# A change to a kernel

A Trainium2 kernel in raw Bass. Each change is traced through the code before it is run; then its result is given, and at the end why.

## The inputs

From the reference program:

~~~python
D_MODEL = 2048
BATCH = 1
SEQ = 256
DEPTH = 2
CHUNK = 64
Q_BLOCK = 128
N_MIXERS = 2
N_MLA_LAYERS = (DEPTH + 1) // 2
N_FOX_LAYERS = DEPTH // 2
MLA_HEADS = 16
MLA_Q_LORA = 512
MLA_KV_LORA = 512
MLA_NOPE_DIM = 128
MLA_ROPE_DIM = 64
MLA_V_DIM = 128
ROPE_THETA = 10000.0
FOX_HEADS = 16
FOX_HEAD_DIM = D_MODEL // FOX_HEADS
D_FF = -(-8 * D_MODEL // (3 * 256)) * 256
DEEPNORM_ALPHA = (2 * DEPTH) ** 0.25
DEEPNORM_BETA = (8 * DEPTH) ** -0.25
LN_EPS = 1e-5
RMS_EPS = 1e-6
kernel_name = "hybrid_mla_fox_deepnorm_adaln_trunk"
~~~

The reference program's inputs, by name, type and shape:

~~~text
x: float32 [1, 256, 2048]
c: float32 [1, 2048]
positions: int32 [1, 256]
ada_w: float32 [2, 2048, 12288]
ada_b: float32 [2, 12288]
ln1_g: float32 [2, 2048]
ln1_b: float32 [2, 2048]
ln2_g: float32 [2, 2048]
ln2_b: float32 [2, 2048]
ffn_w1: float32 [2, 2048, 5632]
ffn_w3: float32 [2, 2048, 5632]
ffn_w2: float32 [2, 5632, 2048]
mla_w_down: float32 [1, 2048, 1088]
mla_q_norm: float32 [1, 512]
mla_w_uq: float32 [1, 512, 3072]
mla_kv_norm: float32 [1, 512]
mla_w_uk: float32 [1, 512, 2048]
mla_w_uv: float32 [1, 512, 2048]
mla_w_o: float32 [1, 2048, 2048]
fox_w_in: float32 [1, 2048, 6160]
fox_b_f: float32 [1, 16]
fox_w_o: float32 [1, 2048, 2048]
~~~

## The kernel

This version passes the check below. Parts that the changes do not touch are left out, as marked.

~~~python
from contextlib import ExitStack
import numpy as np
import concourse.bass as bass
from concourse import mybir
F32 = mybir.dt.float32
F32R = mybir.dt.float32r
I32 = mybir.dt.int32
ALU = mybir.AluOpType
ACT = mybir.ActivationFunctionType
P = 128
D = 2048
S = 256
T = S // P
KC = D // P
LAYERS = 2
CHUNK = 64
H = 16
DH = 128
LORA = 512
ROPE = 64
RH = ROPE // 2
QH = DH + ROPE
ROPE_THETA = 10000.0
D_FF = -(-8 * D // (3 * 256)) * 256
ALPHA = (2 * LAYERS) ** 0.25
LN_EPS = 1e-5
RMS_EPS = 1e-6
MLA_SCALE = QH ** -0.5
FOX_SCALE = DH ** -0.5
MASKED = -1e30
NB = 512
UC = 2
UNIT = UC * NB
RING = 4
SHIFT = 4
MODS = 6
FF_PASSES = [6, 5]
assert sum(FF_PASSES) * NB == D_FF
U_CHUNKS = max(FF_PASSES) * NB // P
SH_A, SC_A, G_A, SH_F, SC_F, G_F = range(MODS)
FIRST_SLOTS = 6
EARLY = SC_F
EARLY_UNITS = range(24, 43, 2)
EARLY_LAG = 2
EARLY_REST = 48
POOL_PARTS = [G_A, SH_F, G_F] + [MODS + s for s in range(MODS)]
def early_chunks(unit):
    if unit in EARLY_UNITS:
        return [EARLY_UNITS.index(unit)]
    return range(len(EARLY_UNITS), KC) if unit == EARLY_REST else []
class Count:
    def __init__(self):
        self.n, self.i, self.per, self.start = 0, None, 0, 0
    def at(self, d=0):
        return self.n + d if self.i is None else self.i * self.per + (self.n + d)
    def enter(self, i, per):
        self.i, self.per, self.start = i, per, self.n
    def leave(self, times):
        assert self.n == self.start + self.per, (self.n, self.start, self.per)
        self.n, self.i = self.start + self.per * times, None
class Place:
    def __init__(self):
        self.unit, self.block, self.turn = Count(), Count(), Count()
        self.turn_act, self.step = Count(), Count()
    def all(self):
        return self.unit, self.block, self.turn, self.turn_act, self.step
def loop(eng, times, place, body, *, units=0, blocks=0, turns=0, turns_act=0, steps=0):
    with eng.Fori(0, times) as i:
        for count, per in zip(place.all(), (units, blocks, turns, turns_act, steps)):
            count.enter(i, per)
        body(i)
    for count in place.all():
        count.leave(times)
def two_pi_parts():
    left, parts = 2 * np.pi, []
    for _ in range(4):
        e = int(np.floor(np.log2(left)))
        piece = np.floor(left / 2.0 ** (e - 7)) * 2.0 ** (e - 7)
        parts.append(float(piece))
        left -= piece
    return parts + [float(np.float32(left))]
def trunk(nc, A, out):
    x_d = A["x"][0].rearrange("(t p) d -> p t d", p=P)
    out_d = out[0].rearrange("(t p) d -> p t d", p=P)
    def weight(w):
        return w.rearrange("(c p) n -> p c n", p=P)
    base = -(-nc.sbuf_base // 32) * 32
    at = [base]
    def place_at(name, shape, dt, offset):
        return nc.alloc_sbuf_tensor_at(name, shape, dt, offset=offset)
    def new(name, shape, dt=F32):
        here = at[0]
        at[0] += -(-int(np.prod(shape[1:])) * 4 // 32) * 32
        return place_at(name, shape, dt, here)
    KB = 1024
    a0 = at[0]
    hT_hi = new("hT_hi", [P, KC, S], F32R)
    hT_lo = new("hT_lo", [P, KC, S], F32R)
    mla_k = place_at("mla_k", [P, T, D], F32, a0)
    first_acc = place_at("first_acc", [P, 2, D], F32, a0)
    early_w = place_at("early_w", [P, 2, D], F32, a0 + 16 * KB)
    b0 = at[0]
    at[0] += 48 * KB
    first_w = place_at("first_w", [P, FIRST_SLOTS, D], F32, b0)
    mla_q = place_at("mla_q", [P, T, H * QH], F32, b0)
    mla_v = place_at("mla_v", [P, T, D], F32, b0 + 24 * KB)
    qlT_hi = place_at("qlT_hi", [P, 4, S], F32R, b0 + 24 * KB)
    qlT_lo = place_at("qlT_lo", [P, 4, S], F32R, b0 + 28 * KB)
    lat = place_at("lat", [P, 2, T, LORA], F32, b0 + 32 * KB)
    kvT_hi = place_at("kvT_hi", [P, 4, S], F32R, b0 + 40 * KB)
    kvT_lo = place_at("kvT_lo", [P, 4, S], F32R, b0 + 44 * KB)
    fox_qkv = place_at("fox_qkv", [P, T, 3 * D], F32, b0)
    uT_hi = place_at("uT_hi", [P, U_CHUNKS, S], F32R, b0)
    uT_lo = place_at("uT_lo", [P, U_CHUNKS, S], F32R, b0 + 24 * KB)
    c0 = at[0]
    ln_bc = new("ln_bc", [P, 2, D])
    qkT = place_at("qkT", [P, 2, 2 * S], F32, c0)
    qpT = place_at("qpT", [ROPE, 2, S], F32, c0 + 4 * KB)
    kpT = place_at("kpT", [ROPE, S], F32, c0 + 6 * KB)
    s_sb = place_at("s_sb", [P, 2, 3 * P], F32, c0 + 7 * KB)
    p_sb = place_at("p_sb", [P, 2, 3 * P], F32, c0 + 10 * KB)
    pT = place_at("pT", [P, 2, 3 * P], F32, c0 + 13 * KB)
    rope_t = place_at("rope_t", [P, 4, H, RH], F32, c0 + 8 * KB)
    rows = place_at("rows", [P, 4, P], F32, c0)
    ang = place_at("ang", [P, 6, T, RH], F32, c0 + 2 * KB)
    silu = place_at("silu", [P, T, NB], F32, c0)
    u = place_at("u", [P, T, NB], F32, c0 + 4 * KB)
    xa = new("xa", [P, T, D])
    gate = new("gate", [P, D])
    ada_acc = new("ada_acc", [P, D])
    ada_w = new("ada_w", [P, 2, D])
    raw = new("raw", [P, RING, UNIT])
    whi = new("whi", [P, RING, UNIT], F32R)
    wlo = new("wlo", [P, RING, UNIT], F32R)
    tmp = new("tmp", [P, 2, NB])
    ident = new("ident", [P, P])
    tri = new("tri", [P, S])
    mla_mask = new("mla_mask", [P, 3 * P])
    fox_mask = new("fox_mask", [P, 3 * P])
    ones = new("ones", [P, 8])
    ln_col = new("ln_col", [P, 4, LAYERS, KC])
    nrm_col = new("nrm_col", [P, 24])
    adab_col = new("adab_col", [P, LAYERS * MODS, KC])
    c_act = new("c_act", [P, KC])
    mod = new("mod", [P, LAYERS * MODS, KC])
    gcol = new("gcol", [P, 2, KC])
    stats = new("stats", [P, T, 4 * 6])
    mv = new("mv", [P, T, 2])
    ssq = new("ssq", [P, 2, T])
# ... lines 150 to 153 left out
    nmean = new("nmean", [P, 2])
    cos = new("cos", [P, T, RH])
    sin = new("sin", [P, T, RH])
    inv = new("inv", [P, RH])
    pos_i = new("pos_i", [P, T], I32)
    pos_f = new("pos_f", [P, T])
    kpe = new("kpe", [P, T, ROPE])
    bf = new("bf", [P, H])
    logf = new("logf", [P, 8, T, H])
    cumT = new("cumT", [H, 2, S])
    smax = new("smax", [P, 2, 2])
    nmax = new("nmax", [P, 2, 2])
    psums = new("psums", [P, 2, 2])
    pinv = new("pinv", [P, 2, 2])
    assert at[0] <= nc.sbuf_usable_end, (at[0], nc.sbuf_usable_end)
    with ExitStack() as ctx:
        ps = ctx.enter_context(nc.psum_tensor("ps", [P, 8, NB], F32))
        def sem(name):
            return ctx.enter_context(nc.semaphore(name))
        small_in = sem("small_in")
        x_in = sem("x_in")
        first_in = [sem(f"first_in{i}") for i in range(FIRST_SLOTS)]
        early_in = [sem(f"early_in{i}") for i in range(2)]
        raw_in = [sem(f"raw_in{i}") for i in range(RING)]
        ada_in = [sem(f"ada_in{i}") for i in range(2)]
        ln_in = sem("ln_in")
        out_done = sem("out_done")
        consts = sem("consts")
        hi_ready = sem("hi_ready")
        lo_ready = sem("lo_ready")
        units_used = sem("units_used")
        pair_read = [sem(f"pair_read{i}") for i in range(2)]
        turned = sem("turned")
        turned_act = sem("turned_act")
        turned_out = sem("turned_out")
        dve_step = sem("dve_step")
        act_step = sem("act_step")
        pool_mac = sem("pool_mac")
        pool_prod = sem("pool_prod")
        chunk_seen = sem("chunk_seen")
        first_mac = sem("first_mac")
        early_mac = sem("early_mac")
        acc_reduced = sem("acc_reduced")
        c_ready = sem("c_ready")
        angles = sem("angles")
        sincos = sem("sincos")
        ssq_ready = sem("ssq_ready")
        root_ready = sem("root_ready")
        rstd_ready = sem("rstd_ready")
# ... lines 203 to 206 left out
        norm_act = sem("norm_act")
        xa_updated = sem("xa_updated")
        q_roped = sem("q_roped")
        logf_ready = sem("logf_ready")
        logf_in = sem("logf_in")
        expf = sem("expf")
        qk_turned = sem("qk_turned")
        qk_copied = sem("qk_copied")
        qp_turned = sem("qp_turned")
        qp_copied = sem("qp_copied")
        scored = sem("scored")
        masked = sem("masked")
        max_ready = sem("max_ready")
        exp_done = sem("exp_done")
        p_turned = sem("p_turned")
        pT_copied = sem("pT_copied")
        pv_done = sem("pv_done")
        o_scaled = sem("o_scaled")
        out_ready = sem("out_ready")
        block = ctx.enter_context(nc.Block())
        n_small = 13
        n_consts = 5 + 2 + 4
        def flat(tile):
            return tile[:, :, :].rearrange("p c s -> p (c s)")
        def part_in_down(l, n):
            return l == 0 or n == 0
        def pair_uses(b, p):
            n = (b.n + 1 - p) // 2
            return n if b.i is None else b.i * (b.per // 2) + n
        def unit_loads(unit):
            n = 16 * (unit.n // RING + 1)
            return n if unit.i is None else unit.i * (16 * unit.per // RING) + n
        @block.sync
        def _(sp):
            pl = Place()
            def small(dst, src):
                sp.dma_start(dst, src).then_inc(small_in, 16)
            for r, name in enumerate(("ln1_g", "ln1_b", "ln2_g", "ln2_b")):
                small(rows[r * 32:(r + 1) * 32, 0, :], A[name].rearrange("l (c p) -> (l c) p", p=P))
            small(rows[0:KC, 1, :], A["c"].rearrange("b (c p) -> (b c) p", p=P))
            small(rows[KC:KC + 4, 1, :], A["mla_q_norm"].rearrange("b (c p) -> (b c) p", p=P))
            small(rows[KC + 4:KC + 8, 1, :], A["mla_kv_norm"].rearrange("b (c p) -> (b c) p", p=P))
            for l in range(LAYERS):
                small(rows[0:MODS * KC, 2 + l, :], A["ada_b"][l].rearrange("(c p) -> c p", p=P))
            for t in range(T):
                small(pos_i[:, t:t + 1],
                      A["positions"][0, t * P:(t + 1) * P].rearrange("(p a) -> p a", a=1))
            small(inv[:, :], A["inv_freq"].partition_broadcast(P))
            small(bf[:, :], A["fox_b_f"][0].partition_broadcast(P))
            for n in range(2 * KC):
                k, part, slot = n // 2, (SH_A, SC_A)[n % 2], n % FIRST_SLOTS
                if n >= FIRST_SLOTS:
                    sp.wait_ge(first_mac, n - FIRST_SLOTS + 1)
                sp.dma_start(first_w[:, slot, :],
                             A["ada_w"][0, k * P:(k + 1) * P, part * D:(part + 1) * D]
                             ).then_inc(first_in[slot], 16)
                if n == FIRST_SLOTS - 1:
                    sp.dma_start(xa[:, :, :], x_d).then_inc(x_in, 16)
            def load(w, chunk, col, chunks=UC, width=NB):
                s = pl.unit.n % RING
                if pl.unit.i is not None or pl.unit.n >= RING:
                    sp.wait_ge(lo_ready, pl.unit.at(1 - RING))
                dst = raw[:, s, 0:chunks * width].rearrange("p (c n) -> p c n", c=chunks)
                sp.dma_start(dst, w[:, chunk:chunk + chunks, bass.ds(col, width)]
                             ).then_inc(raw_in[s], 16)
                if pl.unit.i is None:
                    for m in early_chunks(pl.unit.n):
                        load_early(m)
                pl.unit.n += 1
            def load_early(m):
                if m < 2:
                    sp.wait_ge(units_used, 2 * KC // UC + 1)
                else:
                    sp.wait_ge(early_mac, m - 1)
                sp.dma_start(early_w[:, m % 2, :],
                             A["ada_w"][0, m * P:(m + 1) * P, EARLY * D:(EARLY + 1) * D]
                             ).then_inc(early_in[m % 2], 16)
            def load_block(w, col, chunk0, chunks):
                for c in range(0, chunks, UC):
                    load(w, chunk0 + c, col)
            def load_ln(k, names, layer):
                if k % 2 == 0:
                    sp.wait_ge(o_scaled, H * (layer + 1))
                else:
                    sp.wait_ge(units_used, pl.unit.at(SHIFT - 4 * (FF_PASSES[-1] * NB // P) // UC))
                for j, name in enumerate(names):
                    sp.dma_start(ln_bc[:, j, :], A[name][layer].partition_broadcast(P)
                                 ).then_inc(ln_in, 16)
            def load_wo(w):
                loop(sp, 2, pl, lambda i: [load_block(w, i * (2 * NB) + j * NB, 0, KC)
                                           for j in range(2)], units=2 * KC // UC)
            def load_ffn(l):
                w1, w3, w2 = (weight(A[n][l]) for n in ("ffn_w1", "ffn_w3", "ffn_w2"))
                first = 0
                for nb in FF_PASSES:
                    def up(i):
                        load_block(w1, i * NB + first * NB, 0, KC)
                        load_block(w3, i * NB + first * NB, 0, KC)
                    loop(sp, nb, pl, up, units=2 * KC // UC)
                    loop(sp, 2, pl, lambda i: [load_block(w2, i * (2 * NB) + j * NB, 4 * first, 4 * nb)
                                               for j in range(2)], units=2 * 4 * nb // UC)
                    first += nb
            down = weight(A["mla_w_down"][0])
            load_block(down, 0, 0, KC)
            load_block(down, LORA, 0, KC)
            load(down, 0, 2 * LORA, chunks=KC, width=ROPE)
            for name, cols in (("mla_w_uq", H * QH), ("mla_w_uk", D), ("mla_w_uv", D)):
                for col in range(0, cols, NB):
                    load_block(weight(A[name][0]), col, 0, LORA // P)
            for col in range(0, D, NB):
                load_block(weight(A["mla_w_o"][0]), col, 0, KC)
            load_ln(0, ("ln1_g", "ln1_b"), 0)
            load_ffn(0)
            load_ln(1, ("ln2_g", "ln2_b"), 0)
            w_in = weight(A["fox_w_in"][0])
            load_block(w_in, 0, 0, KC)
            load_block(w_in, NB, 0, KC)
            load(w_in, 0, 3 * D, chunks=KC, width=H)
            loop(sp, 5, pl, lambda i: [load_block(w_in, i * (2 * NB) + (2 + j) * NB, 0, KC)
                                       for j in range(2)], units=2 * KC // UC)
            load_wo(weight(A["fox_w_o"][0]))
            load_ln(2, ("ln1_g", "ln1_b"), 1)
            load_ffn(1)
            load_ln(3, ("ln2_g", "ln2_b"), 1)
            for t in range(T):
                sp.wait_ge(out_ready, t + 1)
                sp.dma_start(out_d[:, t, :], xa[:, t, :]).then_inc(out_done, 16)
            sp.wait_ge(out_done, 16 * T)
        @block.gpsimd
        def _(pool):
            nc.gpsimd.memset(ones[:, :], 1.0).then_inc(consts, 1)
            nc.gpsimd.memset(ident[:, :], 0.0).then_inc(consts, 1)
            nc.gpsimd.memset(tri[:, :], 1.0).then_inc(consts, 1)
            nc.gpsimd.memset(mla_mask[:, :], 0.0).then_inc(consts, 1)
            nc.gpsimd.memset(fox_mask[:, :], 0.0).then_inc(consts, 1)
            pool.wait_ge(consts, 5)
            nc.gpsimd.affine_select(out=ident[:, :], in_=ident[:, :], compare_op=ALU.not_equal,
                                    fill=1.0, base=0, pattern=[[-1, P]],
                                    channel_multiplier=1).then_inc(consts, 1)
            nc.gpsimd.affine_select(out=tri[:, 0:P], in_=tri[:, 0:P], compare_op=ALU.is_ge,
                                    fill=0.0, base=0, pattern=[[1, P]],
                                    channel_multiplier=-1).then_inc(consts, 1)
            for o in (0, 2 * P):
                nc.gpsimd.memset(mla_mask[0:CHUNK, o + CHUNK:o + P], MASKED).then_inc(consts, 1)
                nc.gpsimd.affine_select(out=fox_mask[:, o:o + P], in_=fox_mask[:, o:o + P],
                                        compare_op=ALU.is_ge, fill=MASKED, base=0,
                                        pattern=[[-1, P]], channel_multiplier=1).then_inc(consts, 1)
            def part(layer, s, r):
                for k in range(KC + 1):
                    if k < KC:
                        if k >= 2 or not isinstance(r, int) or r > 0:
                            pool.wait_ge(pool_mac, r * KC + (k - 1))
                        pool.dma_start(ada_w[:, k % 2, :],
                                       A["ada_w"][layer, k * P:(k + 1) * P, bass.ds(s * D, D)]
                                       ).then_inc(ada_in[k % 2], 16)
                    if k == 0:
                        continue
                    j = k - 1
                    w = ada_w[:, j % 2, :]
                    pool.wait_ge(ada_in[j % 2], r * (8 * KC) + 16 * (j // 2 + 1))
                    pool.sem_inc(chunk_seen, 1)
                    if j == 0:
                        nc.gpsimd.tensor_scalar(ada_acc[:, :], w, c_act[:, 0:1], 0.0,
                                                ALU.mult, ALU.add).then_inc(pool_mac, 1)
                        continue
                    nc.gpsimd.tensor_scalar(w, w, c_act[:, j:j + 1], 0.0,
                                            ALU.mult, ALU.add).then_inc(pool_prod, 1)
                    pool.wait_ge(pool_prod, r * (KC - 1) + j)
                    pool.wait_ge(pool_mac, r * KC + j)
                    nc.gpsimd.tensor_tensor(ada_acc[:, :], ada_acc[:, :], w, ALU.add
                                            ).then_inc(pool_mac, 1)
            pool.wait_ge(first_mac, 2 * KC - 4)
            part(0, G_A, 0)
            pool.wait_ge(acc_reduced, 3)
            part(0, SH_F, 1)
            pool.wait_ge(acc_reduced, MODS - 1)
            part(0, G_F, 2)
            with pool.Fori(0, MODS) as s:
                pool.wait_ge(acc_reduced, s + MODS)
                part(1, s, s + 3)
        @block.scalar
        def _(act):
            pl = Place()
            def split(n):
                for _ in range(n):
                    s = pl.unit.n % RING
                    act.wait_ge(raw_in[s], unit_loads(pl.unit))
                    if pl.unit.i is not None or pl.unit.n >= RING:
                        act.wait_ge(units_used, pl.unit.at(1 - RING))
                    nc.scalar.activation(whi[:, s, :], raw[:, s, :], ACT.Copy).then_inc(hi_ready, 1)
                    pl.unit.n += 1
            def block_done():
                act.wait_ge(units_used, pl.unit.at(-SHIFT))
            def free_pair(ins):
                ins.then_inc(pair_read[pl.block.n % 2], 1)
                pl.block.n += 1
            def copy_block(dst, width=NB):
                block_done()
                p = 2 * (pl.block.n % 2)
                for t in range(T):
                    ins = nc.scalar.activation(dst(t), ps[:, p + t, 0:width], ACT.Copy)
                free_pair(ins)
            def turn_affine(banks, gain, offset=None):
                for b in range(banks):
                    act.wait_ge(turned, pl.turn.at(1))
                    act.wait_ge(turned_out, pl.turn.at(-1))
                    for c in range(UC):
                        i, o = (x[:, c * S:(c + 1) * S] for x in (ps[:, 4 + pl.turn.n % 2, :],
                                                                  tmp[:, pl.turn.n % 2, :]))
                        if offset is None:
                            ins = nc.scalar.activation(o, i, ACT.Copy, scale=gain(UC * b + c))
                        else:
                            ins = nc.scalar.activation(o, i, ACT.Identity, scale=gain(UC * b + c),
                                                       bias=offset(UC * b + c))
                    ins.then_inc(turned_act, 1)
                    pl.turn.n += 1
                    pl.turn_act.n += 1
            def turn_plain(dst, chunk, banks):
                for b in range(banks):
                    act.wait_ge(turned, pl.turn.at(1))
                    nc.scalar.activation(flat(dst)[:, bass.ds(chunk * S + UC * b * S, UC * S)],
                                         ps[:, 4 + pl.turn.n % 2, :], ACT.Copy
                                         ).then_inc(turned_act, 1)
                    pl.turn.n += 1
                    pl.turn_act.n += 1
            def h_turns():
                turn_affine(KC // UC, lambda c: gcol[:, 0, c:c + 1], lambda c: gcol[:, 1, c:c + 1])
            def take_root(norm):
                act.wait_ge(var_ready, norm + 1)
                nc.scalar.activation(root[:, :], var[:, :], ACT.Sqrt).then_inc(root_ready, 1)
            def layer_norm(k):
                take_root(2 + k)
                act.wait_ge(nmean_ready, k + 1)
                nc.scalar.activation(xa[:, 1, :], xa[:, 1, :], ACT.Identity, scale=rstd[:, 1:2],
                                     bias=nmean[:, 1:2]).then_inc(norm_act, 1)
            def latent(which):
                block_done()
                act.wait_ge(turned_out, pl.turn.at())
                p = 2 * (pl.block.n % 2)
                for t in range(T):
# ... lines 447 to 449 left out
                take_root(which)
                act.wait_ge(rstd_ready, which + 1)
                for t in range(T):
                    ins = nc.scalar.activation(lat[:, which, t, :], ps[:, p + t, :], ACT.Copy,
                                               scale=rstd[:, t:t + 1])
                free_pair(ins)
            def attention(layer, scale, out_tile):
                g0 = H * layer
                for i in range(H + 3):
                    if i < H:
                        g = g0 + i
                        act.wait_ge(qk_turned, g + 1)
                        if g >= 2:
                            act.wait_ge(scored, g - 1)
                        nc.scalar.activation(qkT[:, g % 2, :], ps[:, g % 2, :], ACT.Copy
                                             ).then_inc(qk_copied, 1)
                    if 1 <= i <= H:
                        g = g0 + i - 1
                        act.wait_ge(max_ready, g + 1)
                        if g >= 2:
                            act.wait_ge(pT_copied, g - 1)
                        for t, a, b in ((0, 0, P), (1, P, 3 * P)):
                            ins = nc.scalar.activation(p_sb[:, g % 2, a:b], s_sb[:, g % 2, a:b],
# ... lines 473 to 476 left out
                    if i >= 3:
                        g = g0 + i - 3
                        act.wait_ge(pv_done, g + 1)
                        for t in range(T):
                            ins = nc.scalar.activation(out_tile(t, i - 3),
                                                       ps[:, 6 + g % 2, t * P:(t + 1) * P],
                                                       ACT.Copy, scale=pinv[:, g % 2, t:t + 1])
                        ins.then_inc(o_scaled, 1)
            def w_o(layer):
                pl.turn.n += (1 - layer) + 4
                turn_plain(hT_hi, 0, KC // UC)
                def body(i):
                    split(2 * KC // UC)
                    pl.block.n += 2
                loop(act, 2, pl, body, units=2 * KC // UC, blocks=2)
                pl.turn.n += 1
            def ffn(l):
                for n, nb in enumerate(FF_PASSES):
                    def up(i, first=False):
                        split(KC // UC)
                        block_done()
                        pair = pl.block.n % 2
                        if first and n == 0:
                            act.wait_ge(xa_updated, 2 * l + 1)
                        act.wait_ge(pair_read[1 - pair], pair_uses(pl.block, 1 - pair))
                        for t in range(T):
                            ins = nc.scalar.activation(silu[:, t, :], ps[:, 2 * pair + t, :],
# ... lines 504 to 511 left out
                    up(0, first=True)
                    loop(act, nb - 1, pl, up, units=2 * KC // UC, blocks=2, turns=2, turns_act=2)
                    with_part, with_gate = part_in_down(l, n), n == 0
                    pl.turn.n += with_part
                    turn_plain(uT_hi, 4 * (nb - 1), 2)
                    pl.turn.n += 4 * with_gate
                    end = l == LAYERS - 1 and n == len(FF_PASSES) - 1
                    split(4 * 4 * nb // UC - SHIFT * end)
                    pl.block.n += 4
                    if l == 0 and n == 0:
                        pl.turn.n += 1
            act.wait_ge(turned_out, 1)
            nc.scalar.activation(c_act[:, :], nrm_col[:, 0:KC], ACT.Silu).then_inc(c_ready, 1)
            act.wait_ge(angles, 1)
            nc.scalar.activation(sin[:, :, :], ang[:, 4, :, :], ACT.Sin)
            nc.scalar.activation(cos[:, :, :], ang[:, 5, :, :], ACT.Sin).then_inc(sincos, 1)
# ... lines 528 to 535 left out
            split(1)
            copy_block(lambda t: kpe[:, t, :], width=ROPE)
            for j in range(H * QH // NB):
                split(LORA // P // UC)
                copy_block(lambda t: mla_q[:, t, j * NB:(j + 1) * NB])
                if j == 0:
                    turn_affine(2, lambda c: nrm_col[:, KC + 4 + c:KC + 5 + c])
            for dst in (mla_k, mla_v):
                for j in range(D // NB):
                    split(LORA // P // UC)
                    copy_block(lambda t: dst[:, t, j * NB:(j + 1) * NB])
            pl.turn.n += 2
            attention(0, MLA_SCALE, lambda t, h: mla_v[:, t, h * DH:(h + 1) * DH])
# ... lines 549 to 553 left out
            def qkv(i, lead=0):
                for j in range(2):
                    split(KC // UC)
                    copy_block(lambda t: fox_qkv[:, t, bass.ds(i * (2 * NB) + (lead + j) * NB, NB)])
            qkv(0)
            pl.turn.n += 1
            split(1)
            pl.block.n += 1
            act.wait_ge(logf_in, 1)
            nc.scalar.activation(logf[:, 1, :, :], logf[:, 0, :, :], ACT.Exp, scale=-1.0
                                 ).then_inc(expf, 1)
            loop(act, 5, pl, lambda i: qkv(i, 2), units=2 * KC // UC, blocks=2)
            pl.turn.n += 2
            attention(1, FOX_SCALE, lambda t, h: fox_qkv[:, t, 2 * D + h * DH:2 * D + (h + 1) * DH])
            w_o(1)
            layer_norm(2)
            ffn(1)
            layer_norm(3)
        @block.vector
        def _(dve):
            pl = Place()
            def mark(ins):
                ins.then_inc(dve_step, 1)
                pl.step.n += 1
            def own():
                dve.wait_ge(dve_step, pl.step.at())
            def chain(ins):
                mark(ins)
                own()
            def split(n):
                for _ in range(n):
                    s = pl.unit.n % RING
                    dve.wait_ge(hi_ready, pl.unit.at(1))
                    nc.vector.tensor_tensor(wlo[:, s, :], raw[:, s, :], whi[:, s, :].bitcast(F32),
                                            ALU.subtract).then_inc(lo_ready, 1)
                    if pl.unit.i is None:
                        for m in early_chunks(pl.unit.n - EARLY_LAG):
                            early_part(m)
                    pl.unit.n += 1
            def early_part(m):
                dve.wait_ge(early_in[m % 2], 16 * (m // 2 + 1))
                if m == 0:
                    ins = nc.vector.tensor_scalar(gate[:, :], early_w[:, 0, :], c_act[:, 0:1],
                                                  None, ALU.mult)
                else:
                    dve.wait_ge(early_mac, m)
                    ins = nc.vector.scalar_tensor_tensor(out=gate[:, :], in0=early_w[:, m % 2, :],
                                                         scalar=c_act[:, m:m + 1], in1=gate[:, :],
                                                         op0=ALU.mult, op1=ALU.add)
                ins.then_inc(early_mac, 1)
            def block_done():
                dve.wait_ge(units_used, pl.unit.at(-SHIFT))
            def turn_affine(hi, lo, banks):
                for b in range(banks):
                    dve.wait_ge(turned_act, pl.turn_act.at(1))
                    o = slice(b * UC * S, (b + 1) * UC * S)
                    src = tmp[:, pl.turn.n % 2, :]
                    chain(nc.vector.tensor_copy(flat(hi)[:, o], src))
                    nc.vector.tensor_tensor(flat(lo)[:, o], src, flat(hi)[:, o].bitcast(F32),
                                            ALU.subtract).then_inc(turned_out, 1)
                    pl.turn.n += 1
                    pl.turn_act.n += 1
            def turn_plain(hi, lo, chunk, banks):
                for b in range(banks):
                    dve.wait_ge(turned_act, pl.turn_act.at(1))
                    o = bass.ds(chunk * S + UC * b * S, UC * S)
                    nc.vector.tensor_tensor(flat(lo)[:, o], ps[:, 4 + pl.turn.n % 2, :],
                                            flat(hi)[:, o].bitcast(F32), ALU.subtract
                                            ).then_inc(turned_out, 1)
                    pl.turn.n += 1
                    pl.turn_act.n += 1
            def turn_copy(dst, src):
                dve.wait_ge(turned, pl.turn.at(1))
                nc.vector.tensor_copy(dst, src(ps[:, 4 + pl.turn.n % 2, :])).then_inc(turned_out, 1)
                pl.turn.n += 1
            def turns_written():
                dve.wait_ge(turned_out, pl.turn.at())
            def ada_part(q):
                dve.wait_ge(turned, pl.turn.at(1))
                plus = 1.0 if q % MODS in (SC_A, G_A, SC_F, G_F) else 0.0
                for half, done in ((slice(0, KC // 2), acc_reduced), (slice(KC // 2, KC), turned_out)):
                    nc.vector.scalar_tensor_tensor(out=mod[:, q, half],
                                                   in0=ps[:, 4 + pl.turn.n % 2, half], scalar=plus,
                                                   in1=adab_col[:, q, half], op0=ALU.add,
                                                   op1=ALU.add).then_inc(done, 1)
                pl.turn.n += 1
                turns_written()
            def gate_in():
                for j in range(4):
                    turn_copy(gate[:, j * NB:(j + 1) * NB], lambda b: b)
                turns_written()
            def newton(norm):
                dve.wait_ge(root_ready, norm + 1)
                chain(nc.vector.reciprocal(rstd[:, :], root[:, :]))
                chain(nc.vector.tensor_tensor(nt[:, :], rstd[:, :], rstd[:, :], ALU.mult))
                chain(nc.vector.tensor_tensor(nt[:, :], nt[:, :], var[:, :], ALU.mult))
                chain(nc.vector.tensor_scalar(nt[:, :], nt[:, :], -0.5, 1.5, ALU.mult, ALU.add))
                return nc.vector.tensor_tensor(rstd[:, :], rstd[:, :], nt[:, :], ALU.mult)
            def latent(which):
                dve.wait_ge(ssq_ready, which + 1)
                nc.vector.tensor_scalar(var[:, :], ssq[:, which, :], 1.0 / LORA, RMS_EPS,
                                        ALU.mult, ALU.add).then_inc(var_ready, 1)
                newton(which).then_inc(rstd_ready, 1)
                pl.block.n += 1
            def residual(col, stat_col, last):
                block_done()
                pair = pl.block.n % 2
                own()
                for t in range(T):
                    ins = nc.vector.tensor_tensor(tmp[:, t, :], ps[:, 2 * pair + t, :],
                                                  gate[:, bass.ds(col, NB)], ALU.mult)
                ins.then_inc(pair_read[pair], 1)
                pl.block.n += 1
                dve.wait_ge(pair_read[pair], pair_uses(pl.block, pair))
                for t in range(T):
                    mark(nc.vector.tensor_tensor(xa[:, t, bass.ds(col, NB)],
                                                 xa[:, t, bass.ds(col, NB)], tmp[:, t, :],
                                                 ALU.add))
                if last:
                    own()
                    for t in range(T):
                        mark(nc.vector.bn_stats(stats[:, t, bass.ds(stat_col, 6)],
                                                xa[:, t, bass.ds(col, NB)]))
            def affine_cols(cols, layer, to_layer, sh, sc):
                q = to_layer * MODS
                chain(nc.vector.tensor_tensor(gcol[:, 0, :], ln_col[:, cols, layer, :],
                                              mod[:, q + sc, :], ALU.mult))
                chain(nc.vector.tensor_tensor(gcol[:, 1, :], ln_col[:, cols + 1, layer, :],
                                              mod[:, q + sc, :], ALU.mult))
                chain(nc.vector.tensor_tensor(gcol[:, 1, :], gcol[:, 1, :], mod[:, q + sh, :],
                                              ALU.add))
            def layer_norm(k, cols=None):
# ... lines 686 to 689 left out
                nc.vector.tensor_scalar(var[:, :], mv[:, :, 1], LN_EPS, None, ALU.add
                                        ).then_inc(var_ready, 1)
                if cols is not None:
                    affine_cols(*cols)
                chain(newton(2 + k))
# ... lines 695 to 702 left out
            def scale_xa(t, k, alpha=ALPHA):
                if k is None:
                    mark(nc.vector.tensor_scalar(xa[:, t, :], xa[:, t, :], alpha, None, ALU.mult))
                    return
                dve.wait_ge(ln_in, 32 * (k + 1))
                chain(nc.vector.scalar_tensor_tensor(out=xa[:, t, :], in0=xa[:, t, :], scalar=alpha,
# ... lines 709 to 713 left out
                if alpha == 1.0:
                    ins.then_inc(out_ready, 1)
                    return
                if t == T - 1:
                    ins.then_inc(xa_updated, 1)
                    dve.wait_ge(xa_updated, k + 1)
                else:
                    mark(ins)
            def split_scaling(k):
                for t in range(T):
                    split(KC // UC // T)
                    scale_xa(t, k)
            def rope(x0, x1, cs, sn, t0, t1, t2, t3):
                mark(nc.vector.tensor_tensor(t0, x0, cs, ALU.mult))
                mark(nc.vector.tensor_tensor(t1, x1, sn, ALU.mult))
                mark(nc.vector.tensor_tensor(t2, x0, sn, ALU.mult))
                mark(nc.vector.tensor_tensor(t3, x1, cs, ALU.mult))
                own()
                mark(nc.vector.tensor_tensor(x0, t0, t1, ALU.subtract))
                return nc.vector.tensor_tensor(x1, t2, t3, ALU.add)
            def attention(layer, scale, mask, rotary):
                g0 = H * layer
                for i in range(H + 2):
                    if 1 <= i <= H:
# ... lines 738 to 747 left out
                        nc.vector.tensor_scalar(nmax[:, g % 2, :], smax[:, g % 2, :], -scale, None,
                                                ALU.mult).then_inc(max_ready, 1)
                    if rotary and i < H:
                        g = g0 + i
                        dve.wait_ge(qp_turned, g + 1)
                        if g >= 2:
                            dve.wait_ge(scored, g - 1)
                        nc.vector.tensor_copy(qpT[:, g % 2, :], ps[0:ROPE, 6 + g % 2, S:2 * S]
                                              ).then_inc(qp_copied, 1)
                    if i >= 2:
# ... lines 758 to 762 left out
                        nc.vector.tensor_copy(pT[:, g % 2, :], ps[:, 4 + g % 2, 0:3 * P]
                                              ).then_inc(pT_copied, 1)
                    if layer == 0 and i >= 1 and len(EARLY_UNITS) + i - 1 < KC:
                        early_part(len(EARLY_UNITS) + i - 1)
            def w_o(layer):
                if layer == 0:
                    ada_part(EARLY)
                gate_in()
                turn_plain(hT_hi, hT_lo, 0, KC // UC)
                def body(i):
                    for j in range(2):
                        split(KC // UC)
                        residual(i * (2 * NB) + j * NB, i * 12 + j * 6, True)
                loop(dve, 2, pl, body, units=2 * KC // UC, blocks=2, steps=8)
                ada_part((SH_F, 10)[layer])
            def ffn(l):
                for n, nb in enumerate(FF_PASSES):
                    last = n == len(FF_PASSES) - 1
                    def up(i, first=False):
                        if first and n == 0:
                            split_scaling(2 * l)
                        else:
                            split(KC // UC)
                        if not first:
# ... lines 787 to 801 left out
                    if part_in_down(l, n):
                        ada_part(l * MODS + G_F if n == 0 else 7)
                    turn_plain(uT_hi, uT_lo, 4 * (nb - 1), 2)
                    if n == 0:
                        gate_in()
                    nu = 4 * nb // UC
                    for j in range(4):
                        end = last and l == LAYERS - 1 and j == 3
                        split(nu - SHIFT * end)
                        pl.unit.n += SHIFT * end
                        residual(j * NB, j * 6, last)
                    if l == 0 and n == 0:
                        ada_part(6)
            dve.wait_ge(turned, 1)
# ... lines 816 to 844 left out
            for n in range(2 * KC):
                k, acc, slot = n // 2, first_acc[:, n % 2, :], n % FIRST_SLOTS
                dve.wait_ge(first_in[slot], 16 * (n // FIRST_SLOTS + 1))
                if k == 0:
                    ins = nc.vector.tensor_scalar(acc, first_w[:, slot, :], c_act[:, 0:1],
                                                  None, ALU.mult)
                else:
                    dve.wait_ge(first_mac, n - 1)
                    ins = nc.vector.scalar_tensor_tensor(out=acc, in0=first_w[:, slot, :],
# ... lines 854 to 933 left out
            def qkv(i):
                split(2 * KC // UC)
                pl.block.n += 2
# ... lines 937 to 952 left out
        def _(pe):
            pl = Place()
            def bank_free():
                if pl.turn.i is not None or pl.turn.n >= 2:
                    pe.wait_ge(turned_out, pl.turn.at(-1))
            def turn(tile, c0=0):
                bank_free()
                for c in range(UC):
                    for t in range(T):
                        o = c * S + t * P
                        ins = nc.tensor.transpose(ps[:, 4 + pl.turn.n % 2, o:o + P],
                                                  tile(t, c0 + c), ident[:, :])
                ins.then_inc(turned, 1)
                pl.turn.n += 1
            def reduce_part(acc):
                bank_free()
                for j in range(KC):
                    ins = nc.tensor.matmul(ps[:, 4 + pl.turn.n % 2, j:j + 1],
                                           acc(j * P), ones[:, 0:1],
                                           start=True, stop=True)
                ins.then_inc(turned, 1)
                pl.turn.n += 1
            def reduce_pool(q):
                pe.wait_ge(pool_mac, KC * (POOL_PARTS.index(q) + 1))
                reduce_part(lambda o: ada_acc[:, o:o + P])
            def gate_turns(q):
                pe.wait_ge(turned_out, pl.turn.at())
                for j in range(4):
                    bank_free()
                    for c in range(4):
                        ins = nc.tensor.matmul(ps[:, 4 + pl.turn.n % 2, c * P:(c + 1) * P],
                                               mod[:, q, 4 * j + c:4 * j + c + 1].to_broadcast([P, P]),
                                               ident[:, :], start=True, stop=True)
                    ins.then_inc(turned, 1)
                    pl.turn.n += 1
            def products(chunks, hi, lo, *, per_unit=UC, width=NB, before_unit=None):
                pair = pl.block.n % 2
                if pl.block.n >= 2:
# ... lines 991 to 1008 left out
            def turned_products(tile):
                first = pl.turn.n
                def before(unit):
                    banks = range(0 if unit == 0 else 2 * unit + 1, 2 * unit + 3)
                    for b in banks:
                        if b < KC // UC:
                            turn(tile, UC * b)
                    pe.wait_ge(turned_out, first + unit + 1)
                products(KC, hT_hi, hT_lo, before_unit=before)
            def h_products():
                turned_products(lambda t, c: xa[:, t, c * P:(c + 1) * P])
# ... lines 1020 to 1084 left out
            def w_o(layer, o_tile):
                if layer == 0:
                    pe.wait_ge(early_mac, KC)
                    reduce_part(lambda o: gate[:, o:o + P])
                gate_turns(layer * MODS + G_A)
                pe.wait_ge(o_scaled, H * (layer + 1))
                turned_products(o_tile)
                products(KC, hT_hi, hT_lo)
                products(KC, hT_hi, hT_lo)
                products(KC, hT_hi, hT_lo)
                reduce_pool((SH_F, 10)[layer])
            def ffn(l):
                for n, nb in enumerate(FF_PASSES):
                    def turn_u():
                        pair = 1 - pl.block.n % 2
                        pe.wait_ge(pair_read[pair], pair_uses(pl.block, pair))
                        for b in range(2):
                            turn(lambda t, c: u[:, t, c * P:(c + 1) * P], UC * b)
                    def up(i, first=False):
                        if first and n == 0:
                            h_products()
                        else:
                            products(KC, hT_hi, hT_lo)
                        if not first:
                            pair = pl.block.n % 2
                            pe.wait_ge(pair_read[pair], pair_uses(pl.block, pair))
                            for b in range(2):
                                turn(lambda t, c: u[:, t, c * P:(c + 1) * P], UC * b)
                        products(KC, hT_hi, hT_lo)
# ... lines 1114 to 1118 left out
                    def before(unit):
                        if unit == 0 and part_in_down(l, n):
                            reduce_pool(l * MODS + G_F if n == 0 else 7)
                        if unit == 1:
                            turn_u()
                            u_turned.append(pl.turn.n)
                        if unit == 2 and n == 0:
                            gate_turns(l * MODS + G_F)
                        if unit == (4 * nb - 4) // UC:
                            pe.wait_ge(turned_out, u_turned[0])
# ... lines 1129 to 1151 left out
            def turn_latent(which):
                pe.wait_ge(pair_read[which], 1)
                for b in range(2):
                    turn(lambda t, c: lat[:, which, t, c * P:(c + 1) * P], UC * b)
# ... lines 1156 to 1186 left out
            def qkv(i):
                products(KC, hT_hi, hT_lo)
                products(KC, hT_hi, hT_lo)
# ... lines 1190 to 1203 left out
_INS = ["x", "c", "positions", "ada_w", "ada_b", "ln1_g", "ln1_b", "ln2_g", "ln2_b",
        "ffn_w1", "ffn_w3", "ffn_w2", "mla_w_down", "mla_q_norm", "mla_w_uq", "mla_kv_norm",
        "mla_w_uk", "mla_w_uv", "mla_w_o", "fox_w_in", "fox_b_f", "fox_w_o"]
def kernel(**inputs):
# ... lines 1208 to 1213 left out
    A = {name: nc.dram_tensor(f"in_{name}", a.shape, mybir.dt.from_np(a.dtype),
                              kind="ExternalInput").ap() for name, a in arrays.items()}
    out = nc.dram_tensor("out", (1, S, D), F32, kind="ExternalOutput").ap()
# ... lines 1217 to 1220 left out
~~~

## The check

Each version is built for the chip and then run in the instruction-level simulator with its race detector on. The run must end, and the outputs must be finite and agree with the reference within bounds. A version can fail by a data race, a semaphore race, a deadlock, NaN or inf, wrong values, a read of memory that it has not written, or a refusal by the build. The simulator fills memory that was never written with NaN and refuses most reads of bytes that still belong to an earlier tile. The race detector takes semaphore waits and drains, with what follows from them, as order. Queue order serves between TensorE's matmuls and transposes, except in the row-tile case below; on another engine it does not order a compute instruction's write after an earlier compute instruction's read, whatever the distance. It also counts as data races, when nothing orders them, two engines on one PSUM bank and 32-partition quadrant, reads included; two matmuls from different row tiles of one tiling mode into one bank and quadrant; and two Pool instructions in which different Q7 cores both read or both write the same 16 partitions, the cores being counted from each operand's start partition. A wait on an engine's compute instruction covers its earlier compute instructions. Most reads of SBUF or PSUM bytes last written under another tensor's name are refused, padding included.

## Change 1, to the kernel above

~~~diff
--- before.py
+++ after.py
@@ -40,7 +40,7 @@
 SH_A, SC_A, G_A, SH_F, SC_F, G_F = range(MODS)
 FIRST_SLOTS = 6
 EARLY = SC_F
-EARLY_UNITS = range(24, 43, 2)
+EARLY_UNITS = range(26, 43, 4)
 EARLY_LAG = 2
 EARLY_REST = 48
 POOL_PARTS = [G_A, SH_F, G_F] + [MODS + s for s in range(MODS)]
@@ -122,6 +122,7 @@
     pT = place_at("pT", [P, 2, 3 * P], F32, c0 + 13 * KB)
     rope_t = place_at("rope_t", [P, 4, H, RH], F32, c0 + 8 * KB)
     rows = place_at("rows", [P, 4, P], F32, c0)
+    narrow_w = place_at("narrow_w", [P, UNIT], F32, c0 + 4 * KB)
     ang = place_at("ang", [P, 6, T, RH], F32, c0 + 2 * KB)
     silu = place_at("silu", [P, T, NB], F32, c0)
     u = place_at("u", [P, T, NB], F32, c0 + 4 * KB)
@@ -175,6 +176,7 @@
         first_in = [sem(f"first_in{i}") for i in range(FIRST_SLOTS)]
         early_in = [sem(f"early_in{i}") for i in range(2)]
         raw_in = [sem(f"raw_in{i}") for i in range(RING)]
+        narrow_in = sem("narrow_in")
         ada_in = [sem(f"ada_in{i}") for i in range(2)]
         ln_in = sem("ln_in")
         out_done = sem("out_done")
@@ -233,9 +235,17 @@
         def pair_uses(b, p):
             n = (b.n + 1 - p) // 2
             return n if b.i is None else b.i * (b.per // 2) + n
+        narrow_units = {}
         def unit_loads(unit):
-            n = 16 * (unit.n // RING + 1)
+            narrow = sum(m < unit.n and m % RING == unit.n % RING for m in narrow_units)
+            n = 16 * (unit.n // RING + 1 - narrow)
             return n if unit.i is None else unit.i * (16 * unit.per // RING) + n
+        def source(unit):
+            if unit.i is None and unit.n in narrow_units:
+                return narrow_w, narrow_units[unit.n]
+            return raw, UNIT
+        def narrow_load(unit):
+            return 16 * (1 + sum(m < unit.n for m in narrow_units))
         @block.sync
         def _(sp):
             pl = Place()
@@ -253,6 +263,10 @@
                       A["positions"][0, t * P:(t + 1) * P].rearrange("(p a) -> p a", a=1))
             small(inv[:, :], A["inv_freq"].partition_broadcast(P))
             small(bf[:, :], A["fox_b_f"][0].partition_broadcast(P))
+            def load_narrow(w, col, width):
+                dst = narrow_w[:, 0:KC * width].rearrange("p (c n) -> p c n", c=KC)
+                sp.dma_start(dst, w[:, :, col:col + width]).then_inc(narrow_in, 16)
+            down = weight(A["mla_w_down"][0])
             for n in range(2 * KC):
                 k, part, slot = n // 2, (SH_A, SC_A)[n % 2], n % FIRST_SLOTS
                 if n >= FIRST_SLOTS:
@@ -262,12 +276,16 @@
                              ).then_inc(first_in[slot], 16)
                 if n == FIRST_SLOTS - 1:
                     sp.dma_start(xa[:, :, :], x_d).then_inc(x_in, 16)
-            def load(w, chunk, col, chunks=UC, width=NB):
+                    load_narrow(down, 2 * LORA, ROPE)
+            def narrow(width):
+                narrow_units[pl.unit.n] = KC * width
+                pl.unit.n += 1
+            def load(w, chunk, col):
                 s = pl.unit.n % RING
                 if pl.unit.i is not None or pl.unit.n >= RING:
                     sp.wait_ge(lo_ready, pl.unit.at(1 - RING))
-                dst = raw[:, s, 0:chunks * width].rearrange("p (c n) -> p c n", c=chunks)
-                sp.dma_start(dst, w[:, chunk:chunk + chunks, bass.ds(col, width)]
+                dst = raw[:, s, :].rearrange("p (c n) -> p c n", c=UC)
+                sp.dma_start(dst, w[:, chunk:chunk + UC, bass.ds(col, NB)]
                              ).then_inc(raw_in[s], 16)
                 if pl.unit.i is None:
                     for m in early_chunks(pl.unit.n):
@@ -306,10 +324,9 @@
                     loop(sp, 2, pl, lambda i: [load_block(w2, i * (2 * NB) + j * NB, 4 * first, 4 * nb)
                                                for j in range(2)], units=2 * 4 * nb // UC)
                     first += nb
-            down = weight(A["mla_w_down"][0])
             load_block(down, 0, 0, KC)
             load_block(down, LORA, 0, KC)
-            load(down, 0, 2 * LORA, chunks=KC, width=ROPE)
+            narrow(ROPE)
             for name, cols in (("mla_w_uq", H * QH), ("mla_w_uk", D), ("mla_w_uv", D)):
                 for col in range(0, cols, NB):
                     load_block(weight(A[name][0]), col, 0, LORA // P)
@@ -320,8 +337,10 @@
             load_ln(1, ("ln2_g", "ln2_b"), 0)
             w_in = weight(A["fox_w_in"][0])
             load_block(w_in, 0, 0, KC)
+            sp.wait_ge(xa_updated, 2)
+            load_narrow(w_in, 3 * D, H)
             load_block(w_in, NB, 0, KC)
-            load(w_in, 0, 3 * D, chunks=KC, width=H)
+            narrow(H)
             loop(sp, 5, pl, lambda i: [load_block(w_in, i * (2 * NB) + (2 + j) * NB, 0, KC)
                                        for j in range(2)], units=2 * KC // UC)
             load_wo(weight(A["fox_w_o"][0]))
@@ -390,10 +409,15 @@
             def split(n):
                 for _ in range(n):
                     s = pl.unit.n % RING
-                    act.wait_ge(raw_in[s], unit_loads(pl.unit))
+                    src, n = source(pl.unit)
+                    if src is narrow_w:
+                        act.wait_ge(narrow_in, narrow_load(pl.unit))
+                    else:
+                        act.wait_ge(raw_in[s], unit_loads(pl.unit))
                     if pl.unit.i is not None or pl.unit.n >= RING:
                         act.wait_ge(units_used, pl.unit.at(1 - RING))
-                    nc.scalar.activation(whi[:, s, :], raw[:, s, :], ACT.Copy).then_inc(hi_ready, 1)
+                    src = src[:, 0:n] if src is narrow_w else src[:, s, :]
+                    nc.scalar.activation(whi[:, s, 0:n], src, ACT.Copy).then_inc(hi_ready, 1)
                     pl.unit.n += 1
             def block_done():
                 act.wait_ge(units_used, pl.unit.at(-SHIFT))
@@ -584,7 +608,9 @@
                 for _ in range(n):
                     s = pl.unit.n % RING
                     dve.wait_ge(hi_ready, pl.unit.at(1))
-                    nc.vector.tensor_tensor(wlo[:, s, :], raw[:, s, :], whi[:, s, :].bitcast(F32),
+                    src, n = source(pl.unit)
+                    src = src[:, 0:n] if src is narrow_w else src[:, s, :]
+                    nc.vector.tensor_tensor(wlo[:, s, 0:n], src, whi[:, s, 0:n].bitcast(F32),
                                             ALU.subtract).then_inc(lo_ready, 1)
                     if pl.unit.i is None:
                         for m in early_chunks(pl.unit.n - EARLY_LAG):
~~~

### Trace

1. The hunks, in order.
- `EARLY_UNITS` goes from `range(24, 43, 2)` (10 entries) to `range(26, 43, 4)` (5 entries). This affects `early_in`, `early_mac`, `early_w`.
- `narrow_w`, `[P, UNIT]` F32, is placed at c0+4 KB.
- Semaphore `narrow_in` is new.
- `unit_loads` subtracts narrow units. `source` and `narrow_load` are new.
- `load_narrow` is new, and `down` is defined earlier.
- The first narrow load is issued at n == 5. `narrow` only counts a unit, and `load` loses its `chunks` and `width` arguments.
- The old narrow `load` of `mla_w_down` becomes `narrow(ROPE)`.
- For `fox_w_in`, `sp.wait_ge(xa_updated, 2)` and `load_narrow(w_in, 3 * D, H)` come between the loads of blocks 0 and 1, and `narrow(H)` follows block 1.
- ACT `split` takes its source and wait by unit.
- DVE `split` takes its source by unit.

2. Early chunks. The entries are 26, 30, 34, 38, 42, so m = 0..4. SP numbers its units as 16 for the two down blocks, 1 narrow, 12 for uq, 8 for uk and 8 for uv, so `mla_w_o` starts at 45. DVE does the parts at units 28, 32, 36, 40, 44, all among the even units used before. The rest, m = 5..15, load at SP unit 48. DVE's attention does `early_part(5 + i - 1)` for i = 1..11, which fits below H+2 = 18. Part 5 waits `early_in[1]` ≥ 48, met by loads 1, 3 and 5. Load 5 waits `early_mac` ≥ 4, already reached; load 15 waits 14. Does a slot get overwritten while read? Load m waits for part m-2, so it does not. The wait `units_used` ≥ 17 still covers unit 16, the last reader of the old hT contents.

3. Bytes of `narrow_w`: c0+4 KB to c0+8 KB. It overlaps `qpT`, `kpT`, the first KB of `s_sb`, `u`, and the second half of `ln_bc[:, 0, :]`. `rows` ends at c0+2 KB, `ang` at c0+3.5 KB, and `rope_t` begins at c0+8 KB. The first DMA therefore meets no setup buffer. It writes 16*64 = 1024 elements, and unit 16 reads 1024 under the same name. `kpT` and `qpT` come from products that follow that unit, through PE's waits, so the reuse is ordered.

4. Ring counts. Unit 12 is the fourth load of slot 0: 16*(3+1) = 64. Unit 16 is narrow. Unit 20 gives 16*(5+1-1) = 80, the fifth load. Unit 48 gives 16*(12+1-1) = 192, which is twelve real loads. Unit 361 has residue 1, and one narrow unit (357) lies below it: 16*(90+1-1) = 1440, which is 90 real loads. The loop stride 16*per/4 is unchanged. Slot reuse by unit 20 waits `lo_ready` ≥ 17, which covers DVE's read of unit 12. These counts agree.

5. Operands. `whi[:, s, 0:n]` and `wlo[:, s, 0:n]` have n = 1024 or 256, matching KC*width. ACT waits `narrow_in` 16, then 32; DVE follows through `hi_ready`. SBUF operands are legal on both engines. SP's function comes first in the text and fills `narrow_units` for the later ones. The printed part of `products` does not show its weight slices, but the widths stored equal the widths loaded.

6. The second narrow DMA as to data. Does it overwrite `ln_bc` while DVE still reads it? `scale_xa` waits `ln_in` ≥ 32*(k+1), works through its reads, and at t = T-1 increments `xa_updated`. For k = 1 that brings it to 2, and a wait on that instruction covers DVE's earlier ones. Reading order is therefore closed by `sp.wait_ge(xa_updated, 2)`. What this wait needs in order to be met remains to be traced.

7. SP unit numbers at the fox layer. 45 + 32 for w_o gives 77. FFN pass 6 adds 96 + 48 and pass 5 adds 80 + 40, giving 341. Block 0 of `w_in` is units 341..348, block 1 is 349..356, and the narrow unit is 357. At the new wait, only units through 348 have been issued.

8. How far ahead do ACT and DVE split? `block_done` waits `units_used` ≥ `pl.unit.at(-SHIFT)`, with SHIFT = 4, before a block's PSUM is read. For that to mean a finished block, the splitters must stand four units past its end. The tail confirms it: `split(nu - SHIFT * end)` and `split(4 * 4 * nb // UC - SHIFT * end)` drop four units only in the last FFN block, and DVE adds `SHIFT * end` to its count there. So both engines enter the fox layer with `pl.unit.n` = 345, not 341.

9. The k = 1 scaling by DVE. The helper is:
`for t in range(T): split(KC // UC // T); scale_xa(t, k)`.
From 345, t = 0 splits units 345..348, then scales. t = 1 splits 349..352, and only then does `scale_xa(1, 1)` issue the increment that makes `xa_updated` 2. Unit 349 needs `hi_ready` ≥ 350. ACT's `qkv(0)` begins with `split(8)`, again 345..352, and stops at unit 349 on `raw_in[1]`. That load is the first of `load_block(w_in, NB, 0, KC)`, which SP issues after the new wait.

10. Can the cycle be broken by other work? `xa_updated` is incremented in `scale_xa` alone among the printed lines: 1 comes from k = 0 in `ffn(0)`, and 2 needs k = 1. No other engine supplies units 349..352, and SP cannot pass its wait. SP waits for DVE, DVE for ACT, ACT for SP. The DVE lines that call the scaling for the fox layer are left out. If they use `split_scaling(1)` as `ffn` uses `split_scaling(2 * l)`, the cycle is closed. If both halves were scaled before unit 349 is split, the wait would be met.

11. The second narrow unit otherwise. ACT splits 353..360 straight-line in the second half of `qkv(0)`, so 357 is matched with `i is None`. `narrow_load` gives 32 there. A later overwriter, `load_ln(2)`, follows through attention's waits. Nothing new arises.

12. Weighing. Early chunks, ring counts, bytes and names all close. The riskiest line is `sp.wait_ge(xa_updated, 2)` before block 1's loads: with the four-unit lead, the scaling that raises it appears to need units 349..352, whose loads stand behind it. A stop on every schedule is the forecast; the doubt is the hidden fox call on DVE.

Verdict before the run: it deadlocks (chance of passing: 27 in 100).

### Result

The version deadlocked.

~~~text
DeadlockException: Deadlock detected!
simulate(): machine quiescent with 46 timeline(s) still parked — deadlock:
  core 0 I-11703: parked on SemWait { wait: SyncWait { sync_type: semaphore, id: 121, ant_name: Some("lo_ready"), wait_mode: sem_ge_imm, wait_value: Some(350), wait_reg: None }, receive_overhead_ns: 29 }
  core 0 I-117
~~~

## Trying a fix

Step 9 found it. The cut message's `lo_ready` ≥ 350 needs unit 349, whose load stands behind `sp.wait_ge(xa_updated, 2)`; the waiter is likely PE. A repair can issue units 349 to 352 before that wait, yet keep it before the narrow DMA into `ln_bc`'s bytes.

~~~diff
--- before.py
+++ after.py
@@ -338,7 +338,7 @@
             w_in = weight(A["fox_w_in"][0])
             load_block(w_in, 0, 0, KC)
+            load_block(w_in, NB, 0, KC)
             sp.wait_ge(xa_updated, 2)
             load_narrow(w_in, 3 * D, H)
-            load_block(w_in, NB, 0, KC)
             narrow(H)
             loop(sp, 5, pl, lambda i: [load_block(w_in, i * (2 * NB) + (2 + j) * NB, 0, KC)
~~~

The last load of block 1, unit 356, waits `lo_ready` ≥ 353, which DVE reaches by splitting unit 352, before the second scaling. `xa_updated` can then reach 2 without the narrow unit, and unit 357 is first split afterwards. Unit numbers and ring counts stay the same, and `ln_bc` keeps its guard. The remaining risk is a fault in the fox layer that the deadlock hid, perhaps in left-out lines; it looks small. Chance of passing: 88 in 100.

The patched version passed the check.

The run confirms that the wait cycle is gone and that no second fault stood behind it; the patched version was not run on a chip. It does not show which engine was parked, nor the left-out fox call, on which the order of split and scaling in the forecast rests. The patch cures the fault and keeps the guard on `ln_bc`. It gives up some lead of the second narrow load, now issued behind all eight loads of block 1.

## Why change 1 failed

The rule comes from the code: a queue cannot pass a wait whose increment depends on its own later load. A chip would hang too, since the cycle is in the semaphores themselves. The earlier kernel had no such wait there: its narrow load went into the `raw` ring, guarded by `lo_ready` alone, and touched no byte of `ln_bc`.

The trace in hindsight. The forecast was right. Steps 7 to 10 decided it, and they hold. Step 10 rested on the left-out DVE call for the fox layer and said so. The message and the passing run of the patched version, in which those loads no longer stand behind the wait, support that reading. The closures of steps 2 to 6 and 11 cover code that the patched version keeps, and its run met no fault there.

To carry over. When a wait is inserted into a load queue, find the instruction that makes the last needed increment and count, with the consumers' split-ahead included, which units its engine must split first. Every one of those loads that the same queue issues must stand before the wait.
